# A change to a kernel

A Trainium2 kernel in raw Bass. Each change is traced through the code before it is run; then its result is given, and at the end why.

## The inputs

From the reference program:

~~~python
D_MODEL = 1024
BATCH = 1
SEQ = 256
DEPTH = 1
D_MIX = D_MODEL
CONV_WIDTH = D_MIX // 2
CONV_GROUPS = 8
CONV_K = 3
GLA_WIDTH = D_MIX - CONV_WIDTH
GLA_HEADS = 4
GLA_DV = GLA_WIDTH // GLA_HEADS
GLA_DK = GLA_DV // 2
GLA_RANK = 16
GLA_NORMALIZER = 16.0
GLA_CHUNK = 64
N_EXPERTS = 32
TOP_K = 4
D_FF = D_MODEL
SWIGLU_LIMIT = 7.0
SWIGLU_ALPHA = 1.702
MOE_BLOCK = 256
RMS_EPS = 1e-5
D_IN = 3 * CONV_WIDTH + 2 * GLA_HEADS * GLA_DK + 2 * GLA_WIDTH + GLA_RANK
kernel_name = "hybrid_conv_gla_moe_block"
_drawn_inputs = setup_inputs
def setup_inputs(seed: int = 0) -> dict:
    key = jax.random.key(seed)
    ks = jax.random.split(key, 17)
    f32 = jnp.float32
    def nrm(k, shape, scale):
        return jax.random.normal(k, shape, f32) * scale
    return {
        "x": nrm(ks[0], (BATCH, SEQ, D_MODEL), 1.0),
        "norm_mix_g": 1.0 + nrm(ks[1], (DEPTH, D_MODEL), 0.02),
        "w_in": nrm(ks[2], (DEPTH, D_MODEL, D_IN), D_MODEL ** -0.5),
        "conv_w": nrm(ks[3], (DEPTH, CONV_K, CONV_WIDTH), CONV_K ** -0.5),
        "w_gk_up": nrm(ks[4], (DEPTH, GLA_RANK, GLA_HEADS * GLA_DK), GLA_RANK ** -0.5),
        "b_gk_up": nrm(ks[5], (DEPTH, GLA_HEADS * GLA_DK), 0.1),
        "gla_norm_g": 1.0 + nrm(ks[6], (DEPTH, GLA_DV), 0.02),
        "w_out": nrm(ks[7], (DEPTH, D_MIX, D_MODEL), D_MIX ** -0.5),
        "norm_ffn_g": 1.0 + nrm(ks[8], (DEPTH, D_MODEL), 0.02),
        "w_router": nrm(ks[9], (DEPTH, D_MODEL, N_EXPERTS), D_MODEL ** -0.5),
        "b_router": nrm(ks[10], (DEPTH, N_EXPERTS), 0.01),
        "w_gate_up": nrm(ks[11], (DEPTH, N_EXPERTS, D_MODEL, 2 * D_FF), D_MODEL ** -0.5),
        "b_gate_up": nrm(ks[12], (DEPTH, N_EXPERTS, 2 * D_FF), 0.02),
        "w_down": nrm(ks[13], (DEPTH, N_EXPERTS, D_FF, D_MODEL), D_FF ** -0.5),
        "b_down": nrm(ks[14], (DEPTH, N_EXPERTS, D_MODEL), 0.02),
        "norm_final_g": 1.0 + nrm(ks[15], (D_MODEL,), 0.02),
    }
def setup_inputs(seed=0):
    import zlib
    import numpy as np
    out = dict(_drawn_inputs(seed))
    spreads = {}
    factors = {'gla_norm_g': 3.248,
     'b_router': 2.917,
     'b_gate_up': 6.225,
     'b_down': 7.204,
     'norm_final_g': 2.868}
    for name, (base, spread) in spreads.items():
        noise = np.random.default_rng([zlib.crc32(name.encode()), seed]).standard_normal(out[name].shape)
        drawn = base * np.exp(spread * noise) if base else spread * noise
        out[name] = jnp.asarray(drawn.astype(out[name].dtype))
    for name, factor in factors.items():
        out[name] = (out[name] * factor).astype(out[name].dtype)
    return out
~~~

## The kernel

This version passes the check below. Parts that the changes do not touch are left out, as marked.

~~~python
import numpy as np
import concourse.bass as bass
from concourse import mybir
from contextlib import ExitStack
P = 128
D = 1024
T = 256
TT = T // P
KT = D // P
CONV = 512
CT = CONV // P
TAPS = 3
HEADS = 4
# ... lines 14 to 16 left out
CH = 64
# ... lines 18 to 20 left out
E = 32
TOP = 4
# ... lines 23 to 25 left out
EPS = 1e-5
SLOTS = 64
BLOCKS = T // SLOTS
EXTRA = T * TOP // SLOTS
TABLE = E + 2 * EXTRA
SPLITS = P // E
assert SPLITS == 4
COL_BGK, COL_GLA, COL_CONV, COL_FFN, COL_MIX = 0, 2, 3, 3 + TAPS * CT, 3 + TAPS * CT + KT
NCOLS = COL_MIX + KT
# ... lines 35 to 40 stand in the diff
ITEM_CHUNKS = 6
HALF = 512
# ... lines 43 to 58 left out
def build(nc, x, cols_in, w_in, w_gk_down, w_gk_up, w_out, w_router, b_router, w_gate_up, b_gate_up, w_down, b_down, norm_final_g, out):
# ... lines 60 to 64 left out
    AX = mybir.AxisListType
    ds = bass.ds
# ... lines 67 to 69 left out
    with ctx:
        def sem(name):
            return ctx.enter_context(nc.semaphore(name))
        def at(name, shape, offset, dt=f32):
            return nc.alloc_sbuf_tensor_at(name, shape, dt, offset=LOW + offset)
        def row(names, offset, limit):
            made = []
            for name, shape, dt in names:
                made.append(at(name, shape, offset, dt))
                offset += -(-4 * int(np.prod(shape[1:])) // 32) * 32
            assert offset <= limit, (names[0][0], offset, limit)
            return made
# ... lines 82 to 84 left out
        xs = at("x_sb", [P, TT, D], 0)
        y_t = at("y_t", [P, KT, T], 8192)
        gu_sb, x_t, p_row, p_gate = row((("gu_sb", [P, 2, HALF], f32), ("x_t", [P, KT, SLOTS], f32),
                                         ("p_row", [P, TT, SLOTS], f32), ("p_gate", [P, TT, P], f32)), 8192, 16384)
        x_row = at("x_row", [P, HALF], 8192)
        z = at("z", [P, HALF], 8192 + 2048)
        gates4 = at("gates4", [P, TT, SPLITS, E], 8192 + 2048)
        gates_t = at("gates_t", [P, TT, P], 8192 + 3072)
# ... lines 93 to 106 stand in the diff
             ("hot", [E, BLOCKS - 1, EXTRA], f32), ("n_f", [1, BLOCKS - 1], f32)), 20480, KEPT)
        gk, la, lb, e_neg, e_rem, k_rem, reset, wgk, gkl = row((
            ("gk", [P, PAIRS, T], f32), ("la", [P, PAIRS, T], f32), ("lb", [P, PAIRS, T], f32),
            ("e_neg", [P, PAIRS, T], f32), ("e_rem", [P, PAIRS, T], f32), ("k_rem", [P, PAIRS, T], f32),
# ... lines 111 to 118 left out
        v_row, state, sc = row((
            ("v_row", [P, TT, HEADS * DV], f32), ("state", [P, NCH - 1, PAIRS, 2, DV], f32),
            ("sc", [P, TT, HEADS, P], f32)), slot_at(8), slot_at(9))
        g_t, sil, conv, u_t = row((
# ... lines 123 to 132 stand in the diff
        slot1x = at("slot1x", [P, BLOCKS, P], slot_at(SPARE[0]) + 12288)
        bank = [ctx.enter_context(nc.psum_tensor(f"bank{i}", [P, 512], f32)) for i in range(8)]
# ... lines 135 to 140 left out
        s_gfin = sem("g_final_loaded")
        s_slot = [sem(f"slot{i}_loaded") for i in range(RING)]
# ... lines 143 to 154 stand in the diff
        s_trA = sem("transposed_kept_act")
        s_trD = sem("transposed_kept_dve")
# ... lines 157 to 178 left out
        s_op = sem("out_projected")
        s_x2 = sem("x2_ready")
        s_lg = sem("logits_ready")
# ... lines 182 to 187 stand in the diff
        s_hot = sem("hot_ready")
        s_tab = sem("table_summed")
        s_items = sem("items_ready")
        s_table = sem("table_ready")
# ... lines 192 to 197 stand in the diff
        s_xT = sem("x_turned")
        s_xt = sem("x_t_ready")
# ... lines 200 to 215 left out
        s_out = sem("out_stored")
        s_dve = sem("dve_step")
        s_pool = sem("pool_step")
# ... lines 219 to 224 stand in the diff
            return ring[mix_slot(c)][:, :].rearrange("p (k n) -> p k n", k=k)
        def weights(it, j):
# ... lines 227 to 229 left out
        def _(sp):
            for t in range(TT):
                sp.dma_start(xs[:, t, :], x_v[:, t, :]).then_inc(s_x[t], 16)
            for c in range(MIX_CHUNKS):
                if c >= MIX_SLOTS:
                    sp.wait_ge(s_used, c - MIX_SLOTS + 1)
                src = w_in[c] if c < WO else w_out[c - WO]
                sp.dma_start(ring[mix_slot(c)][:, :], src).then_inc(s_slot[mix_slot(c)], 16)
            def load(it, j, e):
                if isinstance(e, int):
                    src = w_gate_up[e, j] if j < 4 else w_down[e, j - 4]
                else:
                    src = (w_gate_up[ds(e, 1), j] if j < 4 else w_down[ds(e, 1), j - 4]).rearrange("e p n -> p (e n)")
                sp.dma_start(ring[expert_slot(it, j)][:, :], src).then_inc(s_slot[expert_slot(it, j)], 16)
# ... lines 244 to 285 left out
        def _(pool):
            steps = [0]
            def link(ins):
                steps[0] += 1
                ins.then_inc(s_pool, 1)
                pool.wait_ge(s_pool, steps[0])
# ... lines 292 to 317 left out
            pool.iota(table_f[:, 0:E], pattern=[[1, E]], base=0,
                      channel_multiplier=0, allow_small_or_imprecise_dtypes=True).then_inc(s_const, 1)
# ... lines 320 to 323 left out
            pool.wait_ge(s_used, MIX_CHUNKS + LAST + ITEM_CHUNKS - RING + 1)
# ... lines 325 to 327 left out
        def _(act_e):
            act_e.preload_act_table_set("natural_log_exp_and_others")
            act_e.dma_start(cols[:, :], cols_in).then_inc(s_cols, 16)
            act_e.dma_start(wgk[:, :, :], w_gk_down.rearrange("p (k r) -> p k r", k=KT)).then_inc(s_small, 16)
            act_e.dma_start(wgu[:, :, :], w_gk_up[0].rearrange("r (a p) -> r a p", p=P)).then_inc(s_small, 16)
# ... lines 333 to 349 stand in the diff
                for k in range(2 * i, 2 * i + 2):
                    c = slice((k % 2) * T, (k % 2 + 1) * T)
                    ins = act_e.activation(h_t[:, k, :], bank[i][:, c], ACT.Copy, scale=cols[:, COL_MIX + k:COL_MIX + k + 1])
                ins.then_inc(s_trA, 1)
            act_e.dma_start(wr[:, :, :], w_router.rearrange("p (k n) -> p k n", k=KT)).then_inc(s_late, 16)
            act_e.dma_start(br_bc[:, :], b_router.partition_broadcast(P)[:, 0, :]).then_inc(s_late, 16)
# ... lines 356 to 359 left out
            def keep(n):
                what, i = PROJ[n]
                src = bank[n % 4]
# ... lines 363 to 380 left out
            act_e.activation(la[:, :, :], lb[:, :, :], ACT.Ln, bias=one_c[:, 0:1]).then_inc(s_ln, 1)
            keep(3)
            act_e.wait_ge(s_cs, 1)
            act_e.activation(e_pos[:, :, :], lb[:, :, :], ACT.Exp, scale=1.0 / NORMALIZER).then_inc(s_ex, 1)
            act_e.activation(e_neg[:, :, :], lb[:, :, :], ACT.Exp, scale=-1.0 / NORMALIZER).then_inc(s_ex, 1)
            act_e.activation(e_rem[:, :, :], gk[:, :, :], ACT.Exp, scale=1.0 / NORMALIZER).then_inc(s_ex, 1)
# ... lines 387 to 389 left out
            act_e.activation(sil[:, :, :], g_t[:, :, :], ACT.Exp, scale=-1.0).then_inc(s_sg, 1)
            for n in range(7, 9):
                keep(n)
            for i in range(2):
                act_e.wait_ge(s_o, i + 1)
                act_e.activation(o_sq[:, 2 * i:2 * i + 2, :], bank[(7, 4)[i]][:, :].rearrange("p (a t) -> p a t", a=2),
                                 ACT.Square).then_inc(s_osq, 1)
            for i in range(2):
                act_e.wait_ge(s_ms, i + 1)
                o = o_r[:, 2 * i:2 * i + 2, :]
                act_e.activation(o, bank[5 + i][:, :].rearrange("p (a t) -> p a t", a=2), ACT.Ln,
# ... lines 401 to 421 stand in the diff
            def keep_gathered(it):
                act_e.wait_ge(s_xg, it + 1)
                act_e.copy(x_row[:, :], bank[3][:, :]).then_inc(s_xr, 1)
            def evacuate(it, following):
                def keep_gate_up(h):
                    act_e.wait_ge(s_used, it * ITEM_CHUNKS + (MIX_CHUNKS + 2 * h + 2))
                    act_e.copy(gu_sb[:, h, :], bank[h][:, :]).then_inc(s_guk, 1)
                def sigmoid(h):
                    act_e.wait_ge(s_gl, it * 2 + (h + 1))
                    act_e.activation(g_sig[:, :, :], g_lim[:, :, :], ACT.Sigmoid, scale=ALPHA).then_inc(s_sig, 1)
                act_e.wait_ge(s_pt, it + 1)
                act_e.copy(p_t[:, :], bank[3][:, 0:T]).then_inc(s_ptk, 1)
# ... lines 434 to 442 left out
                act_e.copy(z[:, :], bank[0][:, :]).then_inc(s_z, 1)
            keep_gathered(0)
            for it in range(E):
                if it == 2:
                    act_e.wait_ge(s_items, 1)
# ... lines 448 to 452 left out
                    evacuate(it, None)
            act_e.preload_act_table_set("natural_log_exp_and_others")
# ... lines 455 to 461 stand in the diff
            def link(ins):
# ... lines 463 to 484 stand in the diff
                dve.wait_ge(s_tr, i + 1)
                for k in range(2 * i, 2 * i + 2):
                    c = slice((k % 2) * T, (k % 2 + 1) * T)
                    ins = dve.tensor_scalar(h_t[:, k, :], bank[i][:, c], cols[:, COL_MIX + k:COL_MIX + k + 1], None, ALU.mult)
                ins.then_inc(s_trD, 1)
# ... lines 490 to 493 left out
            dve.wait_ge(s_const, 2)
# ... lines 495 to 498 left out
            link(dve.tensor_tensor_scan(out=lb[:, :, :].rearrange("p a t -> p (a t)"),
                                        data0=reset[:, :, :].rearrange("p a t -> p (a t)"),
                                        data1=la[:, :, :].rearrange("p a t -> p (a t)"),
                                        initial=0.0, op0=ALU.mult, op1=ALU.add))
# ... lines 503 to 518 left out
            def keep_scores(t):
                dve.wait_ge(s_sc, t + 1)
                src = bank[5 + t][:, :].rearrange("p (h c) -> p h c", h=HEADS)
# ... lines 522 to 524 left out
            for n in range(NCH - 1):
                dve.wait_ge(s_kv, n + 1)
                kv = bank[(6, 7, 4)[n]][:, :].rearrange("p (a b v) -> p a b v", a=PAIRS, b=2)
                for b in range(2):
# ... lines 529 to 531 left out
                    else:
                        for a in range(PAIRS):
                            last = (n + 1) * CH - 1
# ... lines 535 to 546 left out
            for i in range(2):
# ... lines 548 to 551 left out
                for j in range(TAPS):
                    for c in range(2 * i, 2 * i + 2):
                        w = cols[:, COL_CONV + j * CT + c:COL_CONV + j * CT + c + 1]
                        src = u_pad[:, c, j:j + T]
# ... lines 556 to 561 left out
            for i in range(2):
# ... lines 563 to 566 left out
                dve.tensor_tensor(y_t[:, CT + 2 * i:CT + 2 * i + 2, :], o_r[:, r, :], sil[:, r, :],
                                  ALU.mult).then_inc(s_ygla, 1)
            for i in range(2):
                r = slice(2 * i, 2 * i + 2)
                dve.wait_ge(s_pj, 12 + i)
                dve.tensor_tensor(y_t[:, r, :], two_tiles(11 + i), conv[:, r, :], ALU.mult).then_inc(s_yconv, 1)
            dve.wait_ge(s_late, 16 * 2)
# ... lines 574 to 613 stand in the diff
            link(dve.reciprocal(ngt[:, :], ngt[:, :]))
# ... lines 615 to 624 stand in the diff
                ins.then_inc(s_p, 1)
            def keep_turned(it):
                dve.wait_ge(s_xT, it + 1)
                g = cols[:, COL_FFN:COL_FFN + KT].rearrange("p (a f s) -> p a f s", a=2, s=1)
# ... lines 629 to 642 stand in the diff
                for a in range(b):
                    link(dve.tensor_tensor(place[:, b:b + 1], place[:, b:b + 1], bank[7][0:E, tot + a:tot + a + 1], ALU.add))
            link(dve.scalar_tensor_tensor(out=place[:, :], in0=place[:, :], scalar=1.0, in1=more[:, :],
                                          op0=ALU.add, op1=ALU.mult))
# ... lines 647 to 653 stand in the diff
            for a in range(2):
# ... lines 655 to 658 left out
            def activate(it, e, following):
                def biased(h):
                    dve.wait_ge(s_gu, it * 2 + (h + 1))
                    dve.tensor_tensor(gu_b[:, :, :, :],
                                      bank[2][:, :].rearrange("p (f a s) -> p a f s", a=2, f=4),
                                      bias_t[:, :, 4 * h:4 * h + 4, ds(e, 1)]
                                      .broadcast_to([P, 2, 4, SLOTS]), ALU.add).then_inc(s_gur, 1)
# ... lines 666 to 669 left out
                def multiplied(h):
                    dve.wait_ge(s_ul, it * 2 + (h + 1))
                    dve.wait_ge(s_gl, it * 2 + (h + 1))
                    dve.scalar_tensor_tensor(out=u_lim[:, :, :], in0=u_lim[:, :, :], scalar=1.0,
                                             in1=g_lim[:, :, :], op0=ALU.add, op1=ALU.mult).then_inc(s_um, 1)
                def activated(h):
                    dve.wait_ge(s_sig, it * 2 + (h + 1))
                    dve.wait_ge(s_um, it * 2 + (h + 1))
# ... lines 678 to 684 stand in the diff
                    multiplied(h)
                    activated(h)
                if following is not None:
# ... lines 688 to 692 left out
            with dve.If(n > E):
                dve.wait_ge(s_slot1x, 1)
                with dve.Fori(E, n) as it:
                    e = dve.value_load(table[0:1, ds(it, 1)], min_val=0, max_val=E - 1)
# ... lines 697 to 703 stand in the diff
            for t in range(TT):
                for nn in range(2):
                    dve.wait_ge(s_y, 4 * (E - 1) + (2 * t + nn + 1))
# ... lines 707 to 713 stand in the diff
                                         in1=g_bc[:, :], op0=ALU.mult, op1=ALU.mult).then_inc(s_fin, 1)
        @block.tensor
        def _(pe):
            mm = nc.tensor.matmul
            pe.wait_ge(s_const, 1)
            for t in range(TT):
                pe.wait_ge(s_h, t + 1)
                for k in range(KT):
                    ins = nc.tensor.transpose(bank[k // 2][:, (k % 2) * T + t * P:(k % 2) * T + (t + 1) * P],
                                              h_row[:, t, k * P:(k + 1) * P], ident[:, :])
                    if t == TT - 1 and k % 2 == 1:
                        ins.then_inc(s_tr, 1)
            pe.wait_ge(s_trA, 2)
            pe.wait_ge(s_trD, 2)
# ... lines 728 to 789 left out
            for i in range(2):
                dst = bank[(7, 4)[i]]
                for h in range(2 * i, 2 * i + 2):
                    for t in range(TT):
                        c0 = (h % 2) * T + t * P
                        mm(dst[:, c0:c0 + P], v_row[:, t, h * DV:(h + 1) * DV], sc[:, t, h, :], start=True, stop=False)
                        for n in range(2 * t, 2 * t + 2):
                            if n == 0:
                                continue
                            c1 = c0 + CH * (n % 2)
# ... lines 800 to 804 left out
            for i in range(2):
                pe.wait_ge(s_osq, i + 1)
                pe.wait_ge(s_sck, 2 * (i + 1))
                mm(bank[5 + i][:, :], ones[:, :], o_sq[:, 2 * i:2 * i + 2, :].rearrange("p a t -> p (a t)"),
                   start=True, stop=True).then_inc(s_ms, 1)
# ... lines 810 to 883 stand in the diff
                        ins = mm(bank[7][0:1, 128 + a * EXTRA:128 + (a + 1) * EXTRA],
# ... lines 885 to 890 stand in the diff
                for t in range(TT):
                    for nn in range(2):
                        i = 2 * t + nn
                        ins = mm(y_ps[t][nn][:, :], gates_t[i * E:(i + 1) * E, t, :], bdn[i * E:(i + 1) * E, :],
                                 start=True, stop=True, tile_position=(i * E, 0))
                ins.then_inc(s_mixed, 1)
            def products(it, following):
                def gate_up(j, ks):
                    h = j // 2
                    w = weights(it, j)
                    if 0 in ks:
                        pe.wait_ge(s_slot[expert_slot(it, j)], expert_loaded(it, j))
                    for kk in ks:
                        k = 4 * (j % 2) + kk
                        for a in range(2):
                            ins = mm(bank[h][a * SLOTS:(a + 1) * SLOTS, :], x_t[:, k, :], w[:, kk, a, :],
                                     start=k == 0, stop=k == KT - 1)
                    if 3 in ks:
                        ins.then_inc(s_used, 1)
                def down(j, ks):
# ... lines 911 to 918 left out
                    if k == KT - 1:
                        ins.then_inc(s_dn, 1)
                        pe.wait_ge(s_dn, it + 1)
                        pe.sem_inc(s_used, 1)
                    elif 3 in ks:
                        ins.then_inc(s_used, 1)
                def turn(h):
# ... lines 926 to 928 left out
                    for f in range(4):
                        ins = nc.tensor.transpose(bank[2][:, f * P:(f + 1) * P], gu_sb[:, h, f * P:(f + 1) * P], ident[:, :])
# ... lines 931 to 943 stand in the diff
                pe.wait_ge(s_av, it * 2 + 1)
# ... lines 945 to 947 left out
                if following is not None:
                    pe.wait_ge(s_p, following + 1)
# ... lines 950 to 961 left out
            for it in range(E):
                if it == 2:
                    pe.wait_ge(s_items, 1)
# ... lines 965 to 1007 left out
~~~

## The check

Each version is built for the chip and then run in the instruction-level simulator with its race detector on. The run must end, and the outputs must be finite and agree with the reference within bounds. A version can fail by a data race, a semaphore race, a deadlock, NaN or inf, wrong values, a read of memory that it has not written, or a refusal by the build. The simulator fills memory that was never written with NaN and refuses most reads of bytes that still belong to an earlier tile.

## Change 1, to the kernel above

~~~diff
--- before.py
+++ after.py
@@ -35,6 +35,7 @@
 CHUNK = 4096
 SLOT_BYTES = 4 * CHUNK
 RING = 11
+BIG = 3.0e38
 MIX_CHUNKS = 8
 MIX_SLOTS = 6
 QK, VV, GG, UU, CC, BB, WO = range(7)
@@ -93,14 +94,14 @@
         act, gu_b = row((("act", [P, F // P, SLOTS], f32), ("gu_b", [P, 2, 4, SLOTS], f32)), 16384, 20480)
         bdn = at("bdn", [P, HALF], 16384)
         (p_t, g_lim, u_lim, g_sig, bias_t, ident, ones, before, slot1, gates, rank1, chosen, table, table_f,
-         cols, ss, var, lnv, rstd, tmp2, eps_c, one_c, n_items, cnt, more, block_c, boff_c, exp_c, place, extra1,
+         cols, ss, ss3, rest, root, var, lnv, rstd, tmp2, eps_c, one_c, n_items, cnt, more, block_c, boff_c, exp_c, place, extra1,
          hot, n_f) = row((
              ("p_t", [P, T], f32), ("g_lim", [P, 4, SLOTS], f32), ("u_lim", [P, 4, SLOTS], f32),
              ("g_sig", [P, 4, SLOTS], f32), ("bias_t", [P, 2, F // P, E], f32), ("ident", [P, P], f32),
              ("ones", [P, P], f32), ("before", [P, P], f32), ("slot1", [P, P], f32), ("gates", [P, TT, E], f32),
              ("rank1", [P, TT, E], f32), ("chosen", [P, TT, E], f32), ("table", [1, 2 * TABLE], i32),
              ("table_f", [1, 2 * TABLE], f32), ("cols", [P, NCOLS], f32), ("ss", [P, TT], f32),
-             ("var", [P, TT], f32), ("lnv", [P, TT], f32), ("rstd", [P, TT], f32), ("tmp2", [P, TT], f32),
+             ("ss3", [P, 3], f32), ("rest", [P, 2], f32), ("root", [P, TT], f32), ("var", [P, TT], f32), ("lnv", [P, TT], f32), ("rstd", [P, TT], f32), ("tmp2", [P, TT], f32),
              ("eps_c", [P, 1], f32), ("one_c", [P, 1], f32), ("n_items", [1, 2], i32), ("cnt", [E, 1], f32),
              ("more", [E, BLOCKS - 1], f32), ("block_c", [E, BLOCKS - 1], f32), ("boff_c", [E, BLOCKS - 1], f32),
              ("exp_c", [E, 1], f32), ("place", [E, BLOCKS - 1], f32), ("extra1", [E, EXTRA], f32),
@@ -123,10 +124,10 @@
             ("g_t", [P, HEADS, T], f32), ("sil", [P, HEADS, T], f32), ("conv", [P, CT, T], f32),
             ("u_t", [P, CT, T], f32)), slot_at(9), slot_at(10))
         h_row = at("h_row", [P, TT, D], slot_at(9))
-        h_t, u_pad, wr, wr_g, br_bc, lg, gt, eq, cum, ex, lmax, ngt = row((
+        h_t, u_pad, wr, wr_g, br_bc, lg, left, ex, lmax, four, ngt = row((
             ("h_t", [P, KT, T], f32), ("u_pad", [P, CT, T + TAPS - 1], f32), ("wr", [P, KT, E], f32),
-            ("wr_g", [P, KT, E], f32), ("br_bc", [P, E], f32), ("lg", [P, TT, E], f32), ("gt", [P, TT, E], f32),
-            ("eq", [P, TT, E], f32), ("cum", [P, TT, E], f32), ("ex", [P, TT, E], f32), ("lmax", [P, TT, 8], f32),
+            ("wr_g", [P, KT, E], f32), ("br_bc", [P, E], f32), ("lg", [P, TT, E], f32), ("left", [P, TT, E], f32),
+            ("ex", [P, TT, E], f32), ("lmax", [P, TT, 8], f32), ("four", [P, TT, 8], f32),
             ("ngt", [P, TT], f32)), slot_at(10), slot_at(11))
         y_out = at("y_out", [P, TT, D], slot_at(SPARE[0]))
         g_bc = at("g_bc", [P, D], slot_at(SPARE[0]) + 8192)
@@ -143,12 +144,12 @@
         s_used = sem("chunk_used")
         s_const = sem("consts_ready")
         s_ss = sem("squares_summed")
-        s_var = sem("variance_ready")
+        s_rest = sem("known_squares_ready")
         s_rs = sem("rsqrt_ready")
         s_lv = sem("log_variance_ready")
         s_sp = sem("softplus_step")
         s_ol = sem("o_log_ready")
-        s_rr = sem("rsqrt_refined")
+        s_rstd = sem("rstd_ready")
         s_wr = sem("router_weights_scaled")
         s_h = sem("h_ready")
         s_tr = sem("transposed")
@@ -182,6 +183,7 @@
         s_lgk = sem("logits_less_max")
         s_le = sem("logits_exp")
         s_cho = sem("chosen_ready")
+        s_rk = sem("ranked")
         s_cnt = sem("counted")
         s_more = sem("more_ready")
         s_pref = sem("prefix_ready")
@@ -192,6 +194,7 @@
         s_gt = sem("gates_transposed")
         s_gtk = sem("gates_t_ready")
         s_mixed = sem("router_space_free")
+        s_p0 = sem("first_p_row_ready")
         s_p = sem("p_row_ready")
         s_xg = sem("x_gathered")
         s_xr = sem("x_row_ready")
@@ -219,6 +222,7 @@
         PROJ = [(QK, 0), (QK, 1), ("gk", 0), (VV, 0), (VV, 1), (GG, 0), (GG, 1),
                 (UU, 0), (UU, 1), (CC, 0), (CC, 1), (BB, 0), (BB, 1)]
         OUT_BANK = (5, 6, 1, 2)
+        TURN_BANK = ((0, 3), (0, 6))
         def two_tiles(n):
             return bank[n % 4][:, :].rearrange("p (a t) -> p a t", a=2)
         def chunk_view(c, k):
@@ -333,17 +337,19 @@
             act_e.wait_ge(s_const, 1)
             def square_sum(t, junk):
                 act_e.activation(junk, xs[:, t, :], ACT.Square, accum_out=ss[:, t:t + 1]).then_inc(s_ss, 1)
-            def rsqrt(norm, t):
-                n = norm * TT + t
-                act_e.wait_ge(s_var, n + 1)
-                act_e.activation(lnv[:, t:t + 1], var[:, t:t + 1], ACT.Ln).then_inc(s_lv, 1)
-                act_e.wait_ge(s_lv, n + 1)
-                act_e.activation(rstd[:, t:t + 1], lnv[:, t:t + 1], ACT.Exp, scale=-0.5).then_inc(s_rs, 1)
+            roots = [0]
+            def rsqrt(t, total, plus):
+                roots[0] += 1
+                c = slice(t, t + 1)
+                act_e.activation(lnv[:, c], total, ACT.Ln, scale=1.0 / D, bias=plus).then_inc(s_lv, 1)
+                act_e.wait_ge(s_lv, roots[0])
+                act_e.activation(root[:, c], lnv[:, c], ACT.Exp, scale=-0.5).then_inc(s_rs, 1)
             for t in range(TT):
                 act_e.wait_ge(s_x[t], 16)
                 square_sum(t, h_row[:, t, :])
             for t in range(TT):
-                rsqrt(0, t)
+                act_e.wait_ge(s_ss, t + 1)
+                rsqrt(t, ss[:, t:t + 1], eps_c[:, 0:1])
             act_e.wait_ge(s_cols, 16)
             for i in (0, 2):
                 act_e.wait_ge(s_tr, i + 1)
@@ -401,21 +407,28 @@
                                  scale=1.0 / DV, bias=eps_c[:, 0:1]).then_inc(s_ol, 1)
                 act_e.wait_ge(s_ol, i + 1)
                 act_e.activation(o, o, ACT.Exp, scale=-0.5).then_inc(s_or, 1)
-            for t in range(TT):
-                act_e.wait_ge(s_x2, 2 * (t + 1))
-                if t == 0:
-                    square_sum(t, h_t[:, :, P:T])
-                else:
-                    act_e.wait_ge(s_op, 4)
-                    square_sum(t, y_t[:, 0:CT, :])
-                if t == 0:
-                    rsqrt(1, t)
-                for i in (0, 1):
-                    act_e.wait_ge(s_tr, 4 + 2 * t + i + 1)
-                    act_e.copy(h_t[:, 4 * i:4 * i + 4, t * P:(t + 1) * P],
-                               bank[(0, 3)[i]][:, :].rearrange("p (a t) -> p a t", a=4)).then_inc(s_trA, 1)
-                if t == 1:
-                    rsqrt(1, t)
+            def keep_x2(n, t, k0, k1, dst_bank):
+                act_e.wait_ge(s_tr, 4 + n + 1)
+                c0 = k0 % 4 * P
+                act_e.copy(h_t[:, k0:k1, t * P:(t + 1) * P],
+                           dst_bank[:, c0:c0 + (k1 - k0) * P].rearrange("p (a t) -> p a t", t=P)).then_inc(s_trA, 1)
+            def square_part(i, c0, c1, junk):
+                act_e.wait_ge(s_x2, 2 + i + 1)
+                act_e.activation(junk, xs[:, 1, c0:c1], ACT.Square, accum_out=ss3[:, i:i + 1]).then_inc(s_ss, 1)
+            act_e.wait_ge(s_x2, 2)
+            square_sum(0, h_t[:, :, P:T])
+            act_e.wait_ge(s_ss, TT + 1)
+            rsqrt(0, ss[:, 0:1], eps_c[:, 0:1])
+            keep_x2(0, 0, 0, 4, bank[0])
+            keep_x2(1, 0, 4, 8, bank[3])
+            square_part(0, 0, 512, h_t[:, 4:8, P:T])
+            keep_x2(2, 1, 0, 4, bank[0])
+            square_part(1, 512, 768, bank[7][:, 0:256])
+            keep_x2(3, 1, 4, 6, bank[6])
+            square_part(2, 768, 1024, bank[7][:, 256:512])
+            act_e.wait_ge(s_rest, 1)
+            act_e.wait_ge(s_ss, TT + 4)
+            rsqrt(1, ss3[:, 2:3], rest[:, 0:1])
             act_e.wait_ge(s_lgk, 1)
             act_e.activation(ex[:, :, :], ex[:, :, :], ACT.Exp).then_inc(s_le, 1)
             act_e.preload_act_table_set("sigmoid_and_others")
@@ -455,7 +468,8 @@
             for t in range(TT):
                 act_e.wait_ge(s_x3, TT + t + 1)
                 square_sum(t, y_out[:, t, :])
-                rsqrt(2, t)
+                act_e.wait_ge(s_ss, TT + 4 + t + 1)
+                rsqrt(t, ss[:, t:t + 1], eps_c[:, 0:1])
         @block.vector
         def _(dve):
             steps = [0]
@@ -463,22 +477,22 @@
                 steps[0] += 1
                 ins.then_inc(s_dve, 1)
                 dve.wait_ge(s_dve, steps[0])
-            def rstd_of(norm, t):
-                n = norm * TT + t
+            made = [0]
+            def rstd_of(t, total, plus):
                 c = slice(t, t + 1)
-                dve.wait_ge(s_ss, n + 1)
-                dve.tensor_scalar(var[:, c], ss[:, c], 1.0 / D, EPS, ALU.mult, ALU.add).then_inc(s_var, 1)
-                dve.wait_ge(s_rs, n + 1)
-                dve.tensor_tensor(tmp2[:, c], rstd[:, c], rstd[:, c], ALU.mult).then_inc(s_rr, 1)
-                dve.wait_ge(s_rr, 4 * n + 1)
-                dve.tensor_tensor(tmp2[:, c], tmp2[:, c], var[:, c], ALU.mult).then_inc(s_rr, 1)
-                dve.wait_ge(s_rr, 4 * n + 2)
-                dve.tensor_scalar(tmp2[:, c], tmp2[:, c], -0.5, 1.5, ALU.mult, ALU.add).then_inc(s_rr, 1)
-                dve.wait_ge(s_rr, 4 * n + 3)
-                dve.tensor_tensor(rstd[:, c], rstd[:, c], tmp2[:, c], ALU.mult).then_inc(s_rr, 1)
-                dve.wait_ge(s_rr, 4 * n + 4)
-            for t in range(TT):
-                rstd_of(0, t)
+                dve.tensor_scalar(var[:, c], total, -0.5 / D, plus, ALU.mult, ALU.add).then_inc(s_rstd, 1)
+                dve.wait_ge(s_rs, made[0] // 3 + 1)
+                dve.wait_ge(s_rstd, made[0] + 1)
+                dve.scalar_tensor_tensor(out=tmp2[:, c], in0=root[:, c], scalar=root[:, c], in1=var[:, c],
+                                         op0=ALU.mult, op1=ALU.mult).then_inc(s_rstd, 1)
+                dve.wait_ge(s_rstd, made[0] + 2)
+                dve.scalar_tensor_tensor(out=rstd[:, c], in0=tmp2[:, c], scalar=1.5, in1=root[:, c],
+                                         op0=ALU.add, op1=ALU.mult).then_inc(s_rstd, 1)
+                dve.wait_ge(s_rstd, made[0] + 3)
+                made[0] += 3
+            for t in range(TT):
+                dve.wait_ge(s_ss, t + 1)
+                rstd_of(t, ss[:, t:t + 1], -0.5 * EPS)
                 dve.tensor_scalar(h_row[:, t, :], xs[:, t, :], rstd[:, t:t + 1], None, ALU.mult).then_inc(s_h, 1)
             dve.wait_ge(s_cols, 16)
             for i in (1, 3):
@@ -574,40 +588,48 @@
             dve.tensor_tensor(wr_g[:, :, :], wr[:, :, :],
                               cols[:, COL_FFN:COL_FFN + KT].rearrange("p (k a) -> p k a", a=1).broadcast_to([P, KT, E]),
                               ALU.mult).then_inc(s_wr, 1)
-            for t in range(TT):
-                for n in range(2):
-                    dve.wait_ge(s_op, 2 * t + n + 1)
-                    dve.tensor_tensor(xs[:, t, n * 512:(n + 1) * 512], xs[:, t, n * 512:(n + 1) * 512],
-                                      bank[OUT_BANK[2 * t + n]][:, :], ALU.add).then_inc(s_x2, 1)
-                rstd_of(1, t)
+            def add_out(n, t, c0, c1, src):
+                dve.wait_ge(s_op, n + 1)
+                dve.tensor_tensor(xs[:, t, c0:c1], xs[:, t, c0:c1], src, ALU.add).then_inc(s_x2, 1)
+            def choose(t):
+                link(dve.scalar_tensor_tensor(out=lg[:, t, :], in0=bank[4][:, t * E:(t + 1) * E], scalar=rstd[:, t:t + 1],
+                                              in1=br_bc[:, :], op0=ALU.mult, op1=ALU.add))
+                link(dve.max(out=lmax[:, t, :], in_=lg[:, t, :]))
+                link(dve.tensor_copy(four[:, t, 0:TOP], lmax[:, t, 0:TOP]))
+                link(dve.match_replace(out=left[:, t, :], in_to_replace=four[:, t, :], in_values=lg[:, t, :], imm_value=-BIG))
+                dve.tensor_tensor(chosen[:, t, :], left[:, t, :], lg[:, t, :], ALU.not_equal).then_inc(s_cho, 1)
+            def rank_and_place(t):
+                dve.wait_ge(s_rk, t + 1)
+                link(dve.scalar_tensor_tensor(out=rank1[:, t, :], in0=bank[5][:, t * E:(t + 1) * E], scalar=1.0,
+                                              in1=chosen[:, t, :], op0=ALU.add, op1=ALU.mult))
+                dve.tensor_scalar(p_row[:, t, :], slot1[:, 0:SLOTS], rank1[:, t, 0:1], rstd[:, t:t + 1],
+                                  ALU.is_equal, ALU.mult).then_inc(s_p0, 1)
+            dve.memset(four[:, :, TOP:8], BIG)
+            add_out(0, 0, 0, 512, bank[OUT_BANK[0]][:, :])
+            add_out(1, 0, 512, 1024, bank[OUT_BANK[1]][:, :])
+            dve.wait_ge(s_ss, TT + 1)
+            rstd_of(0, ss[:, 0:1], -0.5 * EPS)
+            add_out(2, 1, 0, 512, bank[OUT_BANK[2]][:, :])
             dve.wait_ge(s_lg, 1)
-            for t in range(TT):
-                ins = dve.scalar_tensor_tensor(out=lg[:, t, :], in0=bank[4][:, t * E:(t + 1) * E], scalar=rstd[:, t:t + 1],
-                                               in1=br_bc[:, :], op0=ALU.mult, op1=ALU.add)
-            link(ins)
-            for t in range(TT):
-                ins = dve.max(out=lmax[:, t, :], in_=lg[:, t, :])
-            link(ins)
-            dve.tensor_tensor(ex[:, :, :], lg[:, :, :], lmax[:, :, 0:1].broadcast_to([P, TT, E]),
-                              ALU.subtract).then_inc(s_lgk, 1)
-            fourth = lmax[:, :, TOP - 1:TOP].broadcast_to([P, TT, E])
-            dve.tensor_tensor(gt[:, :, :], lg[:, :, :], fourth, ALU.is_gt)
-            link(dve.tensor_tensor(eq[:, :, :], lg[:, :, :], fourth, ALU.is_equal))
-            dve.tensor_reduce(ngt[:, :], gt[:, :, :], AX.X, ALU.add)
-            for t in range(TT):
-                ins = dve.tensor_tensor_scan(out=cum[:, t, :], data0=ones[:, 0:E], data1=eq[:, t, :], initial=0.0,
-                                             op0=ALU.mult, op1=ALU.add)
-            link(ins)
-            for t in range(TT):
-                ins = dve.tensor_scalar(cum[:, t, :], cum[:, t, :], ngt[:, t:t + 1], float(TOP), ALU.add, ALU.is_le)
-            link(ins)
-            link(dve.tensor_tensor(eq[:, :, :], eq[:, :, :], cum[:, :, :], ALU.mult))
-            dve.tensor_tensor(chosen[:, :, :], eq[:, :, :], gt[:, :, :], ALU.add).then_inc(s_cho, 1)
-            dve.wait_ge(s_cnt, 1)
-            link(dve.tensor_copy(cnt[:, :], bank[5][0:E, 2 * E:2 * E + 1]))
-            dve.tensor_scalar(more[:, :], block_c[:, :], cnt[:, 0:1], None, ALU.is_lt).then_inc(s_more, 1)
-            link(dve.scalar_tensor_tensor(out=rank1[:, :, :], in0=bank[5][:, 0:TT * E].rearrange("p (t e) -> p t e", t=TT),
-                                          scalar=1.0, in1=chosen[:, :, :], op0=ALU.add, op1=ALU.mult))
+            choose(0)
+            add_out(3, 1, 512, 768, bank[OUT_BANK[3]][:, 0:256])
+            dve.wait_ge(s_const, 3)
+            rank_and_place(0)
+            dve.wait_ge(s_ss, TT + 3)
+            link(dve.tensor_tensor(rest[:, 1:2], ss3[:, 0:1], ss3[:, 1:2], ALU.add))
+            link(dve.tensor_scalar(rest[:, 0:1], rest[:, 1:2], 1.0 / D, EPS, ALU.mult, ALU.add))
+            dve.tensor_scalar(rest[:, 1:2], rest[:, 0:1], -0.5, None, ALU.mult).then_inc(s_rest, 1)
+            dve.wait_ge(s_rest, 1)
+            add_out(4, 1, 768, 1024, bank[OUT_BANK[3]][:, 256:512])
+            dve.wait_ge(s_tr, 4 + 5)
+            dve.tensor_copy(h_t[:, 6:8, P:T], bank[6][:, 2 * P:4 * P].rearrange("p (a t) -> p a t", a=2)).then_inc(s_trD, 1)
+            dve.wait_ge(s_ss, TT + 4)
+            rstd_of(1, ss3[:, 2:3], rest[:, 1:2])
+            dve.wait_ge(s_lg, 2)
+            choose(1)
+            rank_and_place(1)
+            link(dve.tensor_tensor(ex[:, :, :], lg[:, :, :], lmax[:, :, 0:1].broadcast_to([P, TT, E]), ALU.subtract))
+            dve.sem_inc(s_lgk, 1)
             dve.wait_ge(s_le, 1)
             link(dve.tensor_tensor(ex[:, :, :], ex[:, :, :], chosen[:, :, :], ALU.mult))
             link(dve.tensor_reduce(ngt[:, :], ex[:, :, :], AX.X, ALU.add))
@@ -615,10 +637,11 @@
             dve.tensor_tensor(gates[:, :, :], ex[:, :, :],
                               ngt[:, :].rearrange("p (t a) -> p t a", a=1).broadcast_to([P, TT, E]), ALU.mult).then_inc(s_gtk, 1)
             dve.wait_ge(s_gtk, 1)
-            def place_slots(e, slots, slots2):
+            def place_rows(e, slots):
                 for t in range(TT):
                     dve.tensor_scalar(p_row[:, t, :], slots, rank1[:, t, ds(e, 1)], rstd[:, t:t + 1],
                                       ALU.is_equal, ALU.mult)
+            def place_gates(e, slots2):
                 for t in range(TT):
                     ins = dve.tensor_scalar(p_gate[:, t, :], slots2, rank1[:, t, ds(e, 1)],
                                             gates[:, t, ds(e, 1)], ALU.is_equal, ALU.mult)
@@ -629,14 +652,16 @@
                 dve.tensor_tensor(x_t[:, :, :].rearrange("p (a f) s -> p a f s", a=2),
                                   bank[3][:, :].rearrange("p (f a s) -> p a f s", f=4, a=2),
                                   g.broadcast_to([P, 2, 4, SLOTS]), ALU.mult).then_inc(s_xt, 1)
-            dve.wait_ge(s_const, 3)
-            place_slots(0, slot1[:, 0:SLOTS], slot1[:, :])
+            keep_turned(0)
+            place_gates(0, slot1[:, :])
             dve.tensor_copy(gates4[:, :, :, :], gates[:, :, :].rearrange("p t (a e) -> p t a e", a=1)
                             .broadcast_to([P, TT, SPLITS, E])).then_inc(s_gtk, 1)
+            dve.wait_ge(s_cnt, 1)
+            link(dve.tensor_copy(cnt[:, :], bank[5][0:E, 2 * E:2 * E + 1]))
+            dve.tensor_scalar(more[:, :], block_c[:, :], cnt[:, 0:1], None, ALU.is_lt).then_inc(s_more, 1)
             dve.wait_ge(s_pref, 1)
             link(dve.tensor_reduce(n_f[0:1, 0:1], bank[7][0:1, 64:64 + BLOCKS - 1], AX.X, ALU.add))
             dve.tensor_scalar(n_items[0:1, 0:1], n_f[0:1, 0:1], float(E), None, ALU.add).then_inc(s_items, 1)
-            dve.tensor_scalar(n_items[0:1, 1:2], n_f[0:1, 0:1], float(E - 1), None, ALU.add).then_inc(s_items, 1)
             link(dve.tensor_copy(place[:, :], bank[7][0:E, 0:BLOCKS - 1]))
             tot = BLOCKS - 1
             for b in range(1, BLOCKS - 1):
@@ -647,7 +672,6 @@
             for b in range(BLOCKS - 1):
                 ins = dve.tensor_scalar(hot[:, b, :], extra1[:, :], place[:, b:b + 1], None, ALU.is_equal)
             ins.then_inc(s_hot, 1)
-            keep_turned(0)
             dve.wait_ge(s_gt, 1)
             dve.tensor_copy(gates_t[:, :, :], bank[6][:, 0:T].rearrange("e (t p) -> e t p", t=TT)).then_inc(s_gtk, 1)
             dve.wait_ge(s_tab, 1)
@@ -678,7 +702,8 @@
                     dve.tensor_tensor(act[:, 4 * h:4 * h + 4, :], g_sig[:, :, :], u_lim[:, :, :], ALU.mult).then_inc(s_av, 1)
                 if following is not None:
                     dve.wait_ge(s_pt, it + 1)
-                    place_slots(following, slot1[:, 0:SLOTS], slot1[:, :])
+                    place_rows(following, slot1[:, 0:SLOTS])
+                    place_gates(following, slot1[:, :])
                 for h in range(2):
                     biased(h)
                     limited(h)
@@ -697,7 +722,8 @@
                     b = dve.value_load(table[0:1, ds(it + TABLE, 1)], min_val=0, max_val=(BLOCKS - 1) * P)
                     s1 = slot1x[:, :, :].rearrange("p b s -> p (b s)")
                     dve.wait_ge(s_pt, it)
-                    place_slots(e, s1[:, ds(b, SLOTS)], s1[:, ds(b, P)])
+                    place_rows(e, s1[:, ds(b, SLOTS)])
+                    place_gates(e, s1[:, ds(b, P)])
                     keep_turned(it)
                     activate(it, e, None)
                     dve.wait_ge(s_y, it * 4 + 4)
@@ -707,7 +733,8 @@
                     c = slice(nn * 512, (nn + 1) * 512)
                     dve.tensor_tensor(xs[:, t, c], xs[:, t, c], y_ps[t][nn][:, :], ALU.add).then_inc(s_x3, 1)
             for t in range(TT):
-                rstd_of(2, t)
+                dve.wait_ge(s_ss, TT + 4 + t + 1)
+                rstd_of(t, ss[:, t:t + 1], -0.5 * EPS)
                 if t == 0:
                     dve.wait_ge(s_gfin, 16)
                 dve.scalar_tensor_tensor(out=y_out[:, t, :], in0=xs[:, t, :], scalar=rstd[:, t:t + 1],
@@ -810,74 +837,95 @@
             project(11)
             project(12)
             pe.wait_ge(s_ygla, 2)
-            def out_project(t, n):
+            def out_project(t, n, c0, c1, js, last):
                 w = chunk_view(WO + n, KT)
                 if t == 0:
                     pe.wait_ge(s_slot[mix_slot(WO + n)], 32)
-                for j, k in enumerate(list(range(CT, KT)) + list(range(CT))):
+                ks = list(range(CT, KT)) + list(range(CT))
+                for j in js:
+                    k = ks[j]
                     if t == 0 and n == 0 and k in (0, 2):
                         pe.wait_ge(s_yconv, k // 2 + 1)
-                    ins = mm(bank[OUT_BANK[2 * t + n]][:, :], y_t[:, k, t * P:(t + 1) * P], w[:, k, :],
+                    ins = mm(bank[OUT_BANK[2 * t + n]][:, c0:c1], y_t[:, k, t * P:(t + 1) * P], w[:, k, c0:c1],
                              start=j == 0, stop=j == KT - 1)
-                ins.then_inc(s_op, 1)
-            def transpose_x(t):
-                pe.wait_ge(s_x2, 2 * (t + 1))
-                pe.wait_ge(s_trA, 2 + 2 * t)
-                for i in range(2):
-                    for k in range(4):
-                        ins = nc.tensor.transpose(bank[(0, 3)[i]][:, k * P:(k + 1) * P],
-                                                  xs[:, t, (4 * i + k) * P:(4 * i + k + 1) * P], ident[:, :])
-                    ins.then_inc(s_tr, 1)
-            def logits(t):
-                pe.wait_ge(s_trA, 2 + 2 * (t + 1))
-                for k in range(KT):
+                if last:
+                    ins.then_inc(s_op, 1)
+            def transpose_x(t, k0, k1, ready):
+                pe.wait_ge(s_x2, ready)
+                for k in range(k0, k1):
+                    ins = nc.tensor.transpose(bank[TURN_BANK[t][k // 4]][:, k % 4 * P:(k % 4 + 1) * P],
+                                              xs[:, t, k * P:(k + 1) * P], ident[:, :])
+                ins.then_inc(s_tr, 1)
+            def logits(t, k0, k1):
+                for k in range(k0, k1):
                     ins = mm(bank[4][:, t * E:(t + 1) * E], h_t[:, k, t * P:(t + 1) * P], wr_g[:, k, :],
                              start=k == 0, stop=k == KT - 1)
-                return ins
-            out_project(0, 0)
-            out_project(0, 1)
-            out_project(1, 0)
-            transpose_x(0)
-            out_project(1, 1)
-            pe.wait_ge(s_wr, 1)
-            logits(0)
-            pe.wait_ge(s_op, 4)
-            pe.sem_inc(s_used, 2)
-            transpose_x(1)
-            logits(1).then_inc(s_lg, 1)
-            pe.wait_ge(s_cho, 1)
-            pe.wait_ge(s_const, 3)
-            mm(bank[5][:, 0:E], before[:, :], chosen[:, 0, :], start=True, stop=True)
-            mm(bank[5][:, E:2 * E], before[:, :], chosen[:, 1, :], start=True, stop=False)
-            mm(bank[5][:, E:2 * E], ones[:, :], chosen[:, 0, :], start=False, stop=True)
-            for t in range(TT):
-                ins = mm(bank[5][0:E, 2 * E:2 * E + 1], chosen[:, t, :], ones[:, 0:1], start=t == 0, stop=t == TT - 1)
-            ins.then_inc(s_cnt, 1)
-            def gather():
-                for t in range(TT):
+                if k1 == KT:
+                    ins.then_inc(s_lg, 1)
+            def gather(ts=range(TT)):
+                for t in ts:
                     for a in range(2):
                         ins = mm(bank[3][a * SLOTS:(a + 1) * SLOTS, :], p_row[:, t, :], xs[:, t, a * HALF:(a + 1) * HALF],
                                  start=t == 0, stop=t == TT - 1)
-                ins.then_inc(s_xg, 1)
+                if TT - 1 in ts:
+                    ins.then_inc(s_xg, 1)
+            every = range(KT)
+            out_project(0, 0, 0, 512, every, True)
+            out_project(0, 1, 0, 512, every, True)
+            out_project(1, 0, 0, 512, range(0, 4), False)
+            pe.wait_ge(s_trA, 2)
+            transpose_x(0, 0, 4, 1)
+            transpose_x(0, 4, 8, 2)
+            out_project(1, 0, 0, 512, range(4, KT), True)
+            pe.wait_ge(s_wr, 1)
+            pe.wait_ge(s_trA, 4)
+            logits(0, 0, KT)
+            out_project(1, 1, 0, 256, every, True)
+            transpose_x(1, 0, 4, 3)
+            pe.wait_ge(s_cho, 1)
+            pe.wait_ge(s_const, 3)
+            mm(bank[5][:, 0:E], before[:, :], chosen[:, 0, :], start=True, stop=True).then_inc(s_rk, 1)
+            mm(bank[5][:, E:2 * E], ones[:, :], chosen[:, 0, :], start=True, stop=False)
+            pe.wait_ge(s_trA, 5)
+            logits(1, 0, 4)
+            out_project(1, 1, 256, 512, range(0, 3), False)
+            transpose_x(1, 4, 6, 4)
+            out_project(1, 1, 256, 512, range(3, 6), False)
+            pe.wait_ge(s_p0, 1)
+            gather([0])
+            pe.wait_ge(s_trA, 6)
+            logits(1, 4, 6)
+            out_project(1, 1, 256, 512, range(6, KT), True)
+            pe.wait_ge(s_op, 5)
+            pe.sem_inc(s_used, 2)
+            transpose_x(1, 6, 8, 5)
+            pe.wait_ge(s_trD, 3)
+            logits(1, 6, 8)
+            pe.wait_ge(s_cho, 2)
+            mm(bank[5][:, E:2 * E], before[:, :], chosen[:, 1, :], start=False, stop=True).then_inc(s_rk, 1)
+            for t in range(TT):
+                ins = mm(bank[5][0:E, 2 * E:2 * E + 1], chosen[:, t, :], ones[:, 0:1], start=t == 0, stop=t == TT - 1)
+            ins.then_inc(s_cnt, 1)
+            pe.wait_ge(s_p0, 2)
+            gather([1])
+            nb = BLOCKS - 1
             def turn_gathered(it):
                 pe.wait_ge(s_xr, it + 1)
                 for f in range(4):
                     ins = nc.tensor.transpose(bank[3][:, f * P:(f + 1) * P], x_row[:, f * P:(f + 1) * P], ident[:, :])
                 ins.then_inc(s_xT, 1)
-            pe.wait_ge(s_p, 1)
-            gather()
-            pe.wait_ge(s_more, 1)
-            nb = BLOCKS - 1
-            mm(bank[7][0:E, 0:nb], before[0:E, 0:E], more[:, :], start=True, stop=True)
-            mm(bank[7][0:E, nb:2 * nb], ones[0:E, 0:E], more[:, :], start=True, stop=True)
-            mm(bank[7][0:1, 64:64 + nb], ones[0:E, 0:1], more[:, :], start=True, stop=True).then_inc(s_pref, 1)
-            pe.wait_ge(s_gtk, 2)
-            for t in range(TT):
-                ins = nc.tensor.transpose(bank[6][:, t * P:(t + 1) * P],
-                                          gates4[:, t, :, :].rearrange("p a e -> p (a e)"), ident[:, :])
-            ins.then_inc(s_gt, 1)
             turn_gathered(0)
-            def start_sums():
+            def count_extras():
+                pe.wait_ge(s_gtk, 2)
+                for t in range(TT):
+                    ins = nc.tensor.transpose(bank[6][:, t * P:(t + 1) * P],
+                                              gates4[:, t, :, :].rearrange("p a e -> p (a e)"), ident[:, :])
+                ins.then_inc(s_gt, 1)
+                pe.wait_ge(s_more, 1)
+                mm(bank[7][0:E, 0:nb], before[0:E, 0:E], more[:, :], start=True, stop=True)
+                mm(bank[7][0:E, nb:2 * nb], ones[0:E, 0:E], more[:, :], start=True, stop=True)
+                mm(bank[7][0:1, 64:64 + nb], ones[0:E, 0:1], more[:, :], start=True, stop=True).then_inc(s_pref, 1)
+            def fill_table():
                 pe.wait_ge(s_hot, 1)
                 for a in range(2):
                     for b in range(nb):
@@ -885,6 +933,7 @@
                                  exp_c[:, 0:1] if a == 0 else boff_c[:, b:b + 1], hot[:, b, :],
                                  start=b == 0, stop=b == nb - 1)
                 ins.then_inc(s_tab, 1)
+            def start_sums():
                 pe.wait_ge(s_gtk, 3)
                 pe.wait_ge(s_bias, 16 * (1 + SPLITS))
                 pe.wait_ge(s_table, 1)
@@ -931,13 +980,18 @@
                     ins.then_inc(s_gu, 1)
                 pe.wait_ge(s_xt, it + 1)
                 gate_up(0, range(4))
+                pe.wait_ge(s_p, it + 1)
                 for t in range(TT):
                     ins = nc.tensor.transpose(bank[3][:, t * P:(t + 1) * P], p_gate[:, t, :], ident[:, :])
                 ins.then_inc(s_pt, 1)
                 if following == 1:
+                    count_extras()
+                gate_up(1, range(4))
+                if following == 1:
+                    fill_table()
+                gate_up(2, range(0, 2))
+                if following == 1:
                     start_sums()
-                gate_up(1, range(4))
-                gate_up(2, range(0, 2))
                 turn(0)
                 gate_up(2, range(2, 4))
                 gate_up(3, range(4))
~~~

### Trace

1. The diff, in order.
- Adds `BIG`; new KEPT-row tiles `ss3`, `rest`, `root`.
- In the slot-10 row, `gt`, `eq`, `cum` become `left`, `four`.
- Semaphores: `s_var` and `s_rr` become `s_rest` and `s_rstd`; `s_rk`, `s_p0` are new. `TURN_BANK` is added.
- ACT: `rsqrt` reads sums directly; the second norm is split into `square_part` and `keep_x2`, with junk in `h_t` and bank 7.
- DVE: `rstd_of` is rewritten; adds are split by `add_out`; `choose` and `rank_and_place` run per token tile; `place_slots` is split; the second `n_items` write goes; `keep_turned(0)` moves up.
- PE: out-projection, transposes, logits and gather are cut into pieces; `count_extras` moves into `products(0, 1)`, and `fill_table` is split out of `start_sums`.

2. Space. The KEPT row grows by three 32-byte items; its limit is unseen, and the growth is small. Slot-10 row: 8192 + 4128 + 1024 + 1024 + 128 + 256 + 256 + 256 + 64 + 64 + 32 = 15424, below 16384.

3. Is the Newton step right? `var` = -0.5·v; `tmp2` = root·root·var; `rstd` = (tmp2 + 1.5)·root. Correct. For t = 1, `rest[:, 0]` = (a+b)/D + EPS feeds Ln as bias, and `rest[:, 1]` is -0.5 of that. Values agree.

4. Counts. `s_ss`: 2 (first norm), 3 (`square_sum(0)`), then 4, 5, 6, final 7 and 8; waits are TT+1, TT+3, TT+4, TT+4+t+1. `s_rs`: `made` = 6 waits for 3, 9 for 4, 12 for 5; ACT makes one each. `s_tr`: 4, then 5 to 9; `keep_x2(n)` waits for 5+n, and DVE waits for 9. `s_trA` reaches 6, `s_trD` 3. All match.

5. Can the new chain block? PE makes `s_op` 1 and 2; DVE adds, ACT squares, `s_rs` 3. PE makes `s_op` 3, `s_lg` 1, `s_op` 4. DVE makes `s_x2` 3 and `s_cho` 1; PE makes `s_rk` 1. DVE makes `s_x2` 4 and `s_p0` 1. PE transposes (1,4,6), gathers tile 0, waits `s_trA` 6 (ACT needs only `s_tr` 8), and makes `s_op` 5. DVE reaches `add_out(4)` after `s_ss` 5, for which ACT needs `s_x2` 4. Then `s_lg` 2, `s_cho` 2, `s_rk` 2, `s_p0` 2. No cycle.

6. Does early `p_row` overwrite `y_t`? `p_row` follows `gu_sb` (4096) and `x_t` (2048), so it spans 14336 to 14848. That is `y_t[:, 6, 0:128]`. The tile-1 projection reads 14848 to 15360, and tile 0 had finished. Disjoint. `p_gate` at 14848 is written after `s_op` 5. `gu_sb`'s second half overlaps `gates_t`, yet its copy waits for `gate_up(3)`, behind `start_sums` on PE, which completes matmuls in order.

7. `h_t` junk: `square_part(0)` writes `[:, 4:8, P:T]`; DVE's copy to 6:8 comes after `s_ss` TT+3. ACT's `keep_x2(2)` comes after a wait for TT+1 covering `square_sum(0)`. `keep_x2(3)` waits for `s_tr` 8, which PE issues only after `s_trA` 5, past `square_part(0)` on ACT's FIFO. Ordered.

8. Top four. `four` holds four maxima and four BIG values, none of which matches a logit; `match_replace` marks one position for each maximum and `not_equal` gives 0 or 1. The memset of columns 4:8 is followed by linked DVE instructions before the read. Ties still give exactly four.

9. Written-bits. Bank 5 columns E:2E open with `start=True`, and the next matmul in that bank is `before·chosen1` with `start=False`; the counting `start` comes after it. In bank 3, `gather([0])` opens the two partition halves (different quadrants) and nothing writes bank 3 before `gather([1])`, since tile 1 turns in banks 0 and 6. Bank 2's second half starts after the first half's group is complete. Sums survive.

10. Is anything read from a bank while PE writes that bank? Bank 4: `choose(0)` reads 0:E, and PE waits for `s_cho` 1 before `logits(1, 0, 4)`; ordered. Bank 6: the second transpose half comes after `s_trA` 6; ordered.

11. Bank 5: `mm(bank[5][:, 0:E], ...).then_inc(s_rk, 1)` is followed at once by `mm(bank[5][:, E:2 * E], ones, ..., stop=False)`. DVE waits only for `s_rk` 1, then reads `bank[5][:, 0:E]`. Nothing makes the second matmul finish before that read. In practice DVE is likely late, being busy in `add_out(3)`, but that is timing only.

12. Bank 2: `add_out(3, 1, 512, 768, bank[OUT_BANK[3]][:, 0:256])` reads bank 2 after `s_op` 4 and makes `s_x2` 4. PE passes `s_cho` 1 and `s_trA` 5, runs `logits(1, 0, 4)`, then `out_project(1, 1, 256, 512, range(0, 3), False)` writes bank 2 columns 256:512. Does a wait imply the read is over? `s_cho` 1 precedes `add_out(3)`. `s_trA` 5 is `keep_x2(2)`, which needs `s_tr` 7 and `s_x2` 3. The wait for `s_x2` 4 stands in `transpose_x(1, 4, 6, 4)`, after the write. So it stays unordered, same bank, all partitions. The Trainium skill's PSUM page says a TensorE write against a VectorE read in one bank and quadrant collides even at disjoint columns, and asks for semaphores per bank. The read begins just after `s_cho` 1 and lasts about 376 cycles at 0.96 GHz, near 390 ns; PE has six small matmuls first, so the windows lie close.

13. Remaining places. `s_gtk` 1, 2, 3 keep their order. `s_p` rises only in `place_gates`, and PE waits for `it + 1` before the `p_gate` transpose. `count_extras` puts banks 6 and 7 after the gather. The removed write of `n_items[0:1, 1:2]` also removes an `s_items` increment; printed waits ask for 1, while the SP reader is left out.

14. Weighing. Arithmetic, byte overlaps, counts and progress close. What remains is the missing order between PE and DVE in bank 2 and in bank 5. The bytes differ, so a detector working by bytes would let both pass; one that works by bank would report bank 5 or bank 2 first. The forecast is a PSUM bank conflict, with considerable doubt.

Verdict before the run: it fails with a data race (chance of passing: 46 in 100).

### Result

The version failed with a data race.

~~~text
PsumBankConflict: PSUM bank conflict (core 0): DVE READ(bank5) and the earlier PE WRITE(bank5) both use PSUM bank 5, partitions 0-31, and nothing orders them: the earlier instruction is PE instruction #296 and engine DVE is only synchronized with PE instructions through #295.
Prior Instruction I-2950 :  PE Matmult out=[dt.float32@bank5_set+32:[[512, 128], [1, 32]]] in=[dt.float32@chosen_84_set:[[64, 128], [1, 32]], dt.float32@ones_79_set:[[128, 128], [1, 128]]] start_tensor_calc=True stop_tensor_calc=False tile_size=(128, 128) tile_position=(0, 0) 
Current Instruction I-1449 : DVE TensorScalarPtr wait:S[ranked]>=1 out=[dt.float32@rank1_83_set:[[64, 128], [1, 32]]] in=[dt.float32@bank5_set:[[512, 128], [1, 32]], 1, dt.float32@chosen_84_set:[[64, 128], [1, 32]]] op0=AluOpType.add reverse0=False op1=AluOpType.mult reverse1=False apply_transpose=False is_tensor_scalar_addr=False is_scalar_tensor_tensor=True is_tensor_tensor_scan=False negate_second_output=False  update:S[dve_step]++1
~~~

## Trying a fix

Step 11 found it: PE #296 is the `ones` matmul, one past the increment that `rank_and_place(0)` awaits. The counting matmuls repeat the slip after `s_rk` 2, and step 12's bank 2 write is alike. `s_rk`, `s_cnt` and a wait for `s_x2` must cover whole banks.

~~~diff
--- before.py
+++ after.py
@@ -600,5 +600,5 @@
                 dve.tensor_tensor(chosen[:, t, :], left[:, t, :], lg[:, t, :], ALU.not_equal).then_inc(s_cho, 1)
             def rank_and_place(t):
-                dve.wait_ge(s_rk, t + 1)
+                dve.wait_ge((s_rk, s_cnt)[t], 1)
                 link(dve.scalar_tensor_tensor(out=rank1[:, t, :], in0=bank[5][:, t * E:(t + 1) * E], scalar=1.0,
                                               in1=chosen[:, t, :], op0=ALU.add, op1=ALU.mult))
@@ -885,8 +885,9 @@
             pe.wait_ge(s_cho, 1)
             pe.wait_ge(s_const, 3)
-            mm(bank[5][:, 0:E], before[:, :], chosen[:, 0, :], start=True, stop=True).then_inc(s_rk, 1)
-            mm(bank[5][:, E:2 * E], ones[:, :], chosen[:, 0, :], start=True, stop=False)
+            mm(bank[5][:, 0:E], before[:, :], chosen[:, 0, :], start=True, stop=True)
+            mm(bank[5][:, E:2 * E], ones[:, :], chosen[:, 0, :], start=True, stop=False).then_inc(s_rk, 1)
             pe.wait_ge(s_trA, 5)
             logits(1, 0, 4)
+            pe.wait_ge(s_x2, 4)
             out_project(1, 1, 256, 512, range(0, 3), False)
             transpose_x(1, 4, 6, 4)
@@ -903,5 +904,5 @@
             logits(1, 6, 8)
             pe.wait_ge(s_cho, 2)
-            mm(bank[5][:, E:2 * E], before[:, :], chosen[:, 1, :], start=False, stop=True).then_inc(s_rk, 1)
+            mm(bank[5][:, E:2 * E], before[:, :], chosen[:, 1, :], start=False, stop=True)
             for t in range(TT):
                 ins = mm(bank[5][0:E, 2 * E:2 * E + 1], chosen[:, t, :], ones[:, 0:1], start=t == 0, stop=t == TT - 1)
~~~

Each DVE read of bank 5 now follows all earlier PE writes there, and the next write waits for `s_cho` 2, after the first read. Bank 2's second half waits for `s_x2` 4, which needs only `s_op` 4, so no cycle arises. The counting matmuls need only `chosen`. No byte moves. The remaining risk is a fault the first one hid, such as a left-out reader of `n_items` or `s_items`. Chance of passing: 84 in 100.

The patched version passed the check.

The run confirms that the patched orders pass the check; the patched version was not run on a chip. The patch cures the fault. It gives up PE's overlap of `out_project(1, 1, 256, 512, range(0, 3), False)` with `add_out(3)`, and `rank_and_place(1)` now waits for the counting matmuls too. `s_x2` 4 does not need "only `s_op` 4": `dve.wait_ge(s_lg, 1)` and `choose(0)` stand before it. Nothing that DVE waits for up to there needs a PE step after the new wait, so there is still no cycle. No run tested the bank 2 wait alone.

## Why change 1 failed

The rule is in the message and in the Trainium skill's PSUM page: a TensorE write and a VectorE access in one bank and quadrant must be ordered, disjoint columns included.

Before the change, the rank and count matmuls into bank 5 were all covered by one `s_cnt` increment, for which DVE waited, and each output-projection result had a bank to itself.

On a chip, an overlap in time raises PSUM_COLLISION and can corrupt the read. Whether the two overlap here was not run.

The trace in hindsight. Step 11 decided it, with the matmul pair, the `s_rk` 1 wait and the missing order, and it holds. It omits the second site in bank 5, after `s_rk` 2.

Step 12's missing order in bank 2 also follows from the printed lines, but the reported run stopped at bank 5, so the simulator did not report it. The patched version orders both banks.

Step 14 left open whether the detector goes by bytes; the message settles that it goes by bank, since the columns differ. Steps 2 and 13 mention left-out lines without deciding on them.

To carry over. When a PSUM result is handed over while its bank still takes matmuls, check every other TensorE write into the same bank and quadrant, even at disjoint columns: either the reader waits for that write, or the write waits for the reader.
